# A change to a kernel

A Trainium2 kernel in Tile. Each change is traced through the code before it is run; then its result is given, and at the end why.

## The inputs

From the reference program:

~~~python
D_MODEL = 1024
BATCH = 1
SEQ = 512
DEPTH = 2
N_A = max(1, DEPTH // 2)
N_B = DEPTH - N_A
HGRN_HEADS = 8
HGRN_DK = D_MODEL // HGRN_HEADS
HGRN_DV = D_MODEL // HGRN_HEADS
HGRN_FDIM = HGRN_HEADS * HGRN_DK
HGRN_CHUNK = 16
SB_HEADS = 8
SB_HEAD_DIM = 128
SB_DIM = SB_HEADS * SB_HEAD_DIM
SB_QBLOCK = 128
PEER_HEADS = 4
PEER_NKEYS = 128
PEER_N = PEER_NKEYS * PEER_NKEYS
PEER_DK = 256
PEER_TOPK = 16
PEER_TOKEN_BLOCK = 128
NORM_EPS = 1e-6
DEPTH_2 = 1
H_A = 4
DK_A = 128
DV_A = 128
W_A = H_A * DV_A
CONV_W = 4
CHUNK = 64
H_B = 4
R_KV = 128
DV_B = 128
W_B = H_B * DV_B
H_IDX = 8
D_IDX = 64
TOPK_MAX = 256
Q_BLOCK = 128
N_BUCKETS = 32
MAX_EXACT = 16
MAX_DIST = 128
EPS = 1e-6
SPLITS = (3 * W_A, W_A, H_A, H_A, H_B * R_KV, R_KV, W_B, H_IDX * D_IDX, D_IDX, H_IDX)
SPLIT_OFFSETS = (3072 // 2, 2048, 2052, 2056, 2568, 2696, 3208, 3720, 3784)
D_IN = 3792
_drawn_inputs = setup_inputs
def setup_inputs(seed=0):
    out = dict(first_inputs(seed))
    for name, value in second_inputs(seed + 1).items():
        if name != "x":
            out[name + "_2"] = value
    return out
def setup_inputs(seed=0):
    import zlib
    import numpy as np
    out = dict(_drawn_inputs(seed))
    spreads = {}
    factors = {'norm_mix_g': 5.547,
     'norm_ffn_g': 11.333,
     'hgrn_lb_logits': 3.596,
     'hgrn_onorm_g': 7.281,
     'kv_ada_b': 5.399,
     'kv_norm_g': 7.911,
     'final_norm_g': 2.695,
     'b_ada_2': 4.402,
     'g_gdn_2': 27.914,
     'g_kv_2': 8.0,
     'rel_bias_2': 2.828,
     'g_post_2': 10.834}
    for name, (base, spread) in spreads.items():
        noise = np.random.default_rng([zlib.crc32(name.encode()), seed]).standard_normal(out[name].shape)
        drawn = base * np.exp(spread * noise) if base else spread * noise
        out[name] = __import__('jax').numpy.asarray(drawn.astype(out[name].dtype))
    for name, factor in factors.items():
        out[name] = (out[name] * factor).astype(out[name].dtype)
    return out
~~~

## The kernel

This version passes the check below. Parts that the changes do not touch are left out, as marked.

~~~python
import math
from contextlib import ExitStack
import numpy as np
import concourse.bass as bass
import concourse.tile as tile
from concourse import mybir
from concourse._compat import with_exitstack
F = mybir.dt.float32
BF = mybir.dt.bfloat16
I32 = mybir.dt.int32
U32 = mybir.dt.uint32
AF = mybir.ActivationFunctionType
OP = mybir.AluOpType
AX = mybir.AxisListType
PSUM = bass.MemoryType.PSUM
DRAM = bass.MemoryType.DRAM
D = 1024
KC = 8
NB = 4
EPS = 1e-6
NEG = -1e30
MARK = -3e38
GATHER_BUFS = 8
SPREAD = 1.05
UNITS = {(0, 0): 188, (0, 2): 226, (1, 0): 222, (1, 2): 373}
PACE = {(0, 0): 1.05, (0, 2): 1.05, (1, 0): 1.05, (1, 2): 1.1}
ADA_PACE = 1.0
W_BUFS = 4
ARENA = 15488
PE_SLOTS = {(0, 0): (8, 8), (0, 1): (16, 16), (0, 2): (14, 14), (0, 3): (12, 12),
            (1, 0): (12, 12), (1, 1): (12, 12), (1, 2): (10, 10), (1, 3): (4, 20)}
def constants():
    i = np.arange(128)
    r, c = i[:, None], i[None, :]
    f = lambda m: np.asarray(m, np.float32)
    one = np.ones((128, 128), np.float32)
    parts = [
        ("ident", f(r == c)),
        ("anti", f(r + c == 127)),
        ("ones", one),
        ("ntri", -f(r >= c)),
        ("nones", -one),
        ("before", f(r < c)),
    ]
    same = lambda n: (r // n) == (c // n)
    parts.append(("hg0", f(same(16) & (r <= c))))
    for lv, m in enumerate((16, 32, 64)):
        parts.append((f"hg{lv + 1}", f(same(2 * m) & (r % (2 * m) < m) & (c % (2 * m) >= m))))
    parts.append(("tri64", f(same(64) & (r <= c))))
    parts.append(("same64", f(same(64))))
    for lv, m in enumerate((1, 2, 4, 8, 16, 32)):
        parts.append((f"inv{lv}", f(same(2 * m) & (r % (2 * m) < m) & (c % (2 * m) >= m))))
    parts.append(("negm", np.where(c <= r, 0.0, NEG).astype(np.float32)))
    parts.append(("nafter", np.where(r >= c, NEG, 0.0).astype(np.float32)))
    parts.append(("scan", np.tile(f(np.arange(512) % 16 != 0), (128, 1))))
    parts.append(("iota", np.tile(f(np.arange(16)), (128, 1))))
    parts = dict(parts)
    at, cols = {}, 0
    order = ["ident", "ones", "iota", "hg0", "hg1", "hg2", "hg3", "scan", "ntri", "nones", "before", "nafter", "anti", "tri64",
             "same64", "inv0", "inv1", "inv2", "inv3", "inv4", "inv5", "negm"]
    for n in order:
        at[n] = (cols, parts[n].shape[1])
# ... lines 63 to 68 left out
    onehot = f(np.arange(32)[:, None] == bucket[None, :])
    return main, at, np.ascontiguousarray(onehot)
def interleave(*gens):
    live = list(gens)
    while live:
        for g in list(live):
            try:
                yield next(g)
            except StopIteration:
                live.remove(g)
def run(g):
    for _ in g:
        pass
@with_exitstack
def kernel_body(ctx: ExitStack, tc: tile.TileContext, a, at, out, dump=None, stop=None):
    nc = tc.nc
    ctx.enter_context(tc.manual_schedule(engines={mybir.EngineType.SP}))
    sb = ctx.enter_context(tc.tile_pool(name="sb", bufs=1))
    ps = ctx.enter_context(tc.tile_pool(name="ps", bufs=1, space=PSUM))
    dr = ctx.enter_context(tc.tile_pool(name="dr", bufs=1, space=DRAM))
    V, A, T, G, SP = nc.vector, nc.scalar, nc.tensor, nc.gpsimd, nc.sync
    def S(name, shape, dt=F, bufs=1, tag=None):
        if dump is not None:
            n = int(np.prod(shape[1:])) * (2 if dt == BF else 4)
            o = dump.get(tag or name, (0, 0))
            dump[tag or name] = (max(o[0], n), max(o[1], bufs))
        return sb.tile(list(shape), dt, name=name, tag=tag or name, bufs=bufs)
    def t2():
        return S("t2", [128, 512], bufs=10)
    def s1(n=1):
        return S("s1", [128, n], bufs=8, tag="s1" if n == 1 else f"s{n}")
    def mmt():
        return ps.tile([128, 512], F, name="mm", bufs=2)
    def axt():
        return ps.tile([128, 512], F, name="ax", bufs=2)
    def pot():
        return ps.tile([128, 512], F, name="po", bufs=2)
    LNEXP, SIGM, GELU = "natural_log_exp_and_others", "sigmoid_and_others", "gelu_and_others"
    SETS = {AF.Exp: LNEXP, AF.Ln: LNEXP, AF.Sigmoid: SIGM, AF.Gelu: GELU}
    table = {"set": None, "load": None, "ops": []}
    after = mybir.DependencyInfo(mybir.DependencyClass.NoSync, mybir.DependencyReason.DATA)
    def act(out_, in_, fn, **kw):
        s = SETS.get(fn)
        if s and table["set"] != s:
            ld = A.preload_act_table_set(s)
            for i in table["ops"]:
                tc.add_manual_dep(ld.ins, i.ins.name, after, reason="table")
            table.update(set=s, load=ld, ops=[])
        i = A.activation(out_, in_, fn, **kw)
        if s:
            tc.add_manual_dep(i.ins, table["load"].ins.name, after, reason="table")
            table["ops"].append(i)
    def mm(o, lhsT, rhs, start=True, stop=True, **kw):
        T.matmul(o, lhsT, rhs, start=start, stop=stop, **kw)
    def tt(o, x, y, op):
        V.tensor_tensor(o, x, y, op=op)
    def ts(o, x, s, op, s2=None, op2=None):
        if op2 is None:
            V.tensor_scalar(o, x, s, None, op0=op)
        else:
            V.tensor_scalar(o, x, s, s2, op0=op, op1=op2)
    def stt(o, x, s, y, op, op2, **kw):
        V.scalar_tensor_tensor(o, x, s, y, op0=op, op1=op2, **kw)
    def four(p):
        return p.rearrange("p (a b) -> p a b", a=4)
    def each(m):
        return m.unsqueeze(1).to_broadcast([128, 4, 128])
    def b3(ap, n):
        return ap.unsqueeze(2).to_broadcast([ap.shape[0], ap.shape[1], n])
    def piece(name, i):
        o, n = at["pieces"][name][i]
        t = S("w", [128, KC, 256], bufs=W_BUFS)[:, :, :n]
        SP.dma_start(t, a[name][o:o + 128 * KC * n].rearrange("(p k n) -> p k n", p=128, k=KC))
        return t
    def pieces_out(name):
        ts_ = []
        for i in range(4):
            t = S("w", [128, KC, 256], bufs=W_BUFS).rearrange("p a b -> p (a b)").rearrange("p (k n) -> p k n", k=4)
            SP.dma_start(t, a[name][i])
            ts_.append(t)
        return ts_
    def out_part(p, ws, half, xT, t0, ks, first=0, last=7):
        for k in ks:
            mm(p, xT[:, k, t0:t0 + 128], ws[2 * (k // 4) + half][:, k % 4], k == first, k == last)
    arena = S("arena", [128, ARENA])
    def AR(kb, *shape, dt=F):
        o, n = int(kb * 256), int(np.prod(shape))
        assert o + n <= ARENA, (kb, shape)
        v = arena[:, o:o + n]
        if dt != F:
            v = v.bitcast(dt)
        if len(shape) == 2:
            v = v.rearrange("p (a b) -> p a b", a=shape[0])
        elif len(shape) == 3:
            v = v.rearrange("p (a b c) -> p a b c", a=shape[0], b=shape[1])
        return v
    C = {}
    def load_constants(names, dst, q):
        c0 = at[names[0]][0]
        c1 = sum(at[names[-1]])
        q.dma_start(dst[:, :c1 - c0], a["cst"][:, c0:c1])
        for n in names:
            o, w = at[n]
            C[n] = dst[:, o - c0:o - c0 + w]
    eps = S("eps", [128, 1])
    one = S("one", [128, 1])
    H = [S(f"h{b}", [128, D]) for b in range(NB)]
    x_rows = a["x"].rearrange("o s d -> (o s) d")
    out_rows = out.rearrange("o s d -> (o s) d")
    cols = S("vcols", [128, at["ncols"]])
    SP.dma_start(cols, a["vec"])
    load_constants(["ident", "ones", "iota"], S("cst", [128, 272]), A)
    ident = C["ident"]
    SP.dma_start(H[0], x_rows[0:128])
    vecs = {n: cols[:, o:o + w] for n, (o, w) in at["vecs"].items()}
    def rms(src, n):
        junk = S("junk", [128, D], BF)
        v = S("rms", [128, 4], bufs=4)
        act(junk[:, :n], src, AF.Square, accum_out=v[:, 0:1])
        act(v[:, 1:2], v[:, 0:1], AF.Ln, scale=1.0 / n, bias=eps)
        act(v[:, 2:3], v[:, 1:2], AF.Exp, scale=-0.5)
        return v[:, 2:3]
    def norm_T(src, ga, sh, dst, t0, wide=None):
        r = rms(src, D)
        dg = S("dg" if wide is None else "dgv", [128, 128], bufs=3)
        ts(dg, ident, r, OP.mult)
        yield
        for half in range(2):
            p = mmt() if wide is None else wide[:, half * 512:half * 512 + 512]
            for j in range(4):
                k = 4 * half + j
                mm(p[:, j * 128:(j + 1) * 128], src[:, k * 128:(k + 1) * 128], dg)
            for j in range(4):
                k = 4 * half + j
                act(dst[:, k, t0:t0 + 128], p[:, j * 128:(j + 1) * 128], AF.Identity,
                    scale=ga[:, k:k + 1], bias=sh[:, k:k + 1])
            yield
    def projT(p, w, c0, n, xT, Tn):
        for k in range(KC):
            mm(p[:n, :Tn], w[:, k, c0:c0 + n], xT[:, k, :Tn], k == 0, k == KC - 1)
    def proj(p, w, n, xT, t0):
        for k in range(KC):
            mm(p[:, :n], xT[:, k, t0:t0 + 128], w[:, k, :n], k == 0, k == KC - 1)
    def add_gated(b, half, p, gate):
        sl = slice(half * 512, half * 512 + 512)
        tmp = t2()
        tt(tmp, p, gate[:, sl], OP.mult)
        tt(H[b][:, sl], H[b][:, sl], tmp, OP.add)
    def residual(w, xT, blks, gate):
        ws = pieces_out(w)
        for i, b in enumerate(blks):
            for half in range(2):
                p = mmt()
                for k in range(0, KC, 4):
                    out_part(p, ws, half, xT, i * 128, range(k, k + 4))
                    yield
                add_gated(b, half, p, gate)
                yield
    def ada(cact, name, i, bias, dst):
        acc = S("acc", [128, D], bufs=2)
        for k in range(KC):
            w = S("g", [128, D], bufs=GATHER_BUFS)
            SP.dma_start(w, a[name][i, k * 128:k * 128 + 128])
            if k:
                stt(acc, w, cact[:, k:k + 1], acc, OP.mult, OP.add)
            else:
                ts(acc, w, cact[:, 0:1], OP.mult)
            yield
        p = axt()
        for j in range(8):
            mm(p[:, j:j + 1], acc[:, j * 128:j * 128 + 128], one)
        tt(dst, p[:, :8], bias, OP.add)
        yield
    def spread(cols, dst):
        for half in range(2):
            p = axt()
            for j in range(4):
                dg = S("dg", [128, 128], bufs=3)
                ts(dg, ident, cols[:, 4 * half + j:4 * half + j + 1], OP.mult)
                mm(p[:, j * 128:(j + 1) * 128], C["ones"], dg)
            A.copy(dst[:, half * 512:half * 512 + 512], p)
            yield
    mods = {}
    def gain(dst, g, scale):
        stt(dst, scale, 1.0, g, OP.add, OP.mult)
    states = AR(16, 8, 128)
    scm = [AR(20 + 2 * i, 4, 128) for i in range(2)]
    turn = {}
    def rot(name, kb, each, n, *shape):
        i = turn[name] = (turn.get(name, -1) + 1) % n
        return AR(kb + i * each, *shape)
    def hgrn_proj(hp, hT, got):
        w = piece("hgrn_w_in", 8 + hp)
        vn = rot("vn", 24, 2, 2, 2, 256)
        p = mmt()
        for i in range(2):
            proj(p[:, i * 256:i * 256 + 256], w, 256, hT, i * 128)
            yield
        A.copy(vn.rearrange("p a b -> p (a b)"), p)
        raw = []
        for part, nm, kb in ((1, "sf", 36), (0, "qs", 28), (3, "gs", 32)):
            w = piece("hgrn_w_in", 4 * part + hp)
            d = rot(nm, kb, 2, 2, 512)
            p = mmt()
            for hh in range(2):
                projT(p[:, hh * 256:hh * 256 + 256], w, hh * 128, 128, hT, 256)
                yield
            A.copy(d, p)
            raw.append(d)
        sf, qs, gs = raw
        sq, sg = t2(), t2()
        act(sf, sf, AF.Sigmoid)
        act(sq, qs, AF.Sigmoid)
        act(sg, gs, AF.Sigmoid)
        tt(qs, qs, sq, OP.mult)
        for hh in range(2):
            c = slice(hh * 256, hh * 256 + 256)
            h = 2 * hp + hh
            stt(gs[:, c], gs[:, c], vecs["onorm"][:, h:h + 1], sg[:, c], OP.mult, OP.mult)
        yield
        got.append((hp, qs, gs, sf, vn))
    def hgrn_pair(d, blks, og):
        hp, qd, gs, fg, vn = d
        lf, kk, cum, en = t2(), t2(), t2(), t2()
        for hh in range(2):
            c = slice(hh * 256, hh * 256 + 256)
            h = 2 * hp + hh
            ts(fg[:, c], fg[:, c], lb1[:, h:h + 1], OP.mult, lb0[:, h:h + 1], OP.add)
        act(lf, fg, AF.Ln)
        ts(kk, fg, -1.0, OP.mult, 1.0, OP.add)
        yield
        V.tensor_tensor_scan(cum, C["scan"], lf, 0.0, op0=OP.mult, op1=OP.add)
        yield
        ec = lf
        act(ec, cum, AF.Exp)
        act(en, cum, AF.Exp, scale=-1.0)
        yield
        tt(qd, qd, ec, OP.mult)
        kd = kk
        tt(kd, kk, en, OP.mult)
        kx = en
        e = [ec.rearrange("p (c t) -> p c t", t=16)[:, :, 15]]
        tt(kx.rearrange("p (c t) -> p c t", t=16), kd.rearrange("p (c t) -> p c t", t=16), b3(e[0], 16), OP.mult)
        el = S("el", [128, 28], bufs=4)
        yield
        sc = scm[hp % 2]
        cs = [slice(j * 128, j * 128 + 128) for j in range(4)]
        for lv in range(4):
            p = axt()
            for c in cs:
                mm(p[:, c], (kd if lv == 0 else kx)[:, c], qd[:, c])
            V.copy_predicated(sc, each(C[f"hg{lv}"].bitcast(U32)), four(p))
            if lv:
# ... lines 322 to 330 left out
                tt(nx, ev[:, :, 0], ev[:, :, 1], OP.mult)
                e.append(nx)
            yield
        upd = [i for i, b in enumerate(blks) if b < NB - 1]
        pt = axt()
        for hh in range(2):
# ... lines 337 to 339 left out
        for hh in range(2):
            c = slice(hh * 256, hh * 256 + 128 * len(upd))
            A.copy(kn[:, c], pt[:, c])
        yield
        pu = axt()
# ... lines 345 to 349 left out
        for i, b in enumerate(blks):
            for hh in range(2):
# ... lines 352 to 355 left out
                if b == 0:
                    A.copy(states[:, h, :], pu[:, c])
                elif i in upd:
                    stt(states[:, h, :], states[:, h, :], e[3][:, 2 * hh + i:2 * hh + i + 1], pu[:, c], OP.mult, OP.add)
            yield
        sq, rn = kk, lf
        act(sq, po, AF.Square)
        p = axt()
        mm(p, C["ones"], sq)
        yield
        act(rn, p, AF.Ln, scale=1.0 / 128, bias=eps)
        act(rn, rn, AF.Exp, scale=-0.5)
        yield
        tt(sq, po, rn, OP.mult)
        tt(og[:, 2 * hp:2 * hp + 2].rearrange("p a b -> p (a b)"), sq, gs, OP.mult)
        yield
    def hgrn(blks, hT, og, hook=None):
        got = []
        yield from hgrn_proj(0, hT, got)
        for hp in range(4):
            now, nxt = got, []
            gens = [hgrn_pair(d, blks, og) for d in now]
            if hp < 3:
                gens.append(hgrn_proj(hp + 1, hT, nxt))
            yield from interleave(*gens)
            got = nxt
            if hook and hp == 2:
                yield from hook()
    def norm_blocks(blks, ga, sh, dst):
        for i, b in enumerate(blks):
            yield from norm_T(H[b], ga, sh, dst, i * 128)
    skT = {}
    def load_subkeys(l):
        skT[l] = S("skT", [128, 8, 128])
        A.dma_start(skT[l], a["peer_subkeys"][l])
    routed = {}
    def top16(src, w, best, idx):
        V.max(best[:, 0:8], src)
        V.max_index(idx[:, 0:8], best[:, 0:8], src)
        V.match_replace(w, best[:, 0:8], src, MARK)
        V.max(best[:, 8:16], w)
        V.max_index(idx[:, 8:16], best[:, 8:16], w)
    def route_q(l, blks, xTs, qTs, then=None):
        ws = [piece("peer_w_q", 4 * l + q) for q in range(4)]
        for b in blks:
            yield from norm_T(H[b], mods[f"A2{l}"], mods[f"sh2{l}"], xTs[b], 0)
            for half in range(2):
                p = mmt()
                for j in range(4):
                    projT(p[:, j * 128:(j + 1) * 128], ws[2 * half + j // 2], j % 2 * 128, 128, xTs[b], 128)
                    yield
                A.copy(qTs[b][:, 4 * half:4 * half + 4].rearrange("p a b -> p (a b)"), p)
            if then:
                yield from then(b)
    def natural(xT):
        xn = S("xn", [128, D], bufs=2)
        for half in range(2):
            p = axt()
            for j in range(4):
                T.transpose(p[:, j * 128:(j + 1) * 128], xT[:, 4 * half + j], ident)
            A.copy(xn[:, half * 512:half * 512 + 512], p)
            yield
        return xn
    def route_pick(l, b, qT, xT, kb, m=4):
        s = S("rs", [128, 4, 2, 16])
        si = S("ri", [128, 4, 2, 16], U32)
        sf = S("rf", [128, 4, 2, 16])
        best = S("rb", [128, 4, 16])
        flat_ = S("rl", [128, 4, 16], U32)
        fi, ff, ef = S("rfi", [128, 4, 16], U32), S("rff", [128, 4, 16]), S("ref", [128, 2, 4, 16])
        idx = S("idx", [128, 4, 16], I32, bufs=2)
        gt = S("gt", [128, 4, 16], bufs=2)
        cand = AR(kb, 4, 16, 16)
        xn = None
        for h0 in range(0, 4, m):
            hs = slice(h0, h0 + m)
            for h1 in range(h0, h0 + m, 2):
                p = axt()
                js = range(2 * min(2, m))
                for j in js:
                    mm(p[:, j * 128:(j + 1) * 128], qT[:, 2 * h1 + j], skT[l][:, 2 * h1 + j])
                yield
                for j in js:
                    w = rot("rw", kb + 4, 1, 2, 256)
                    h = h1 + j // 2
                    top16(p[:, j * 128:(j + 1) * 128], w[:, :128], s[:, h, j % 2], si[:, h, j % 2])
                    yield
            tt(cand[:, hs], s[:, hs, 0].unsqueeze(3).to_broadcast([128, m, 16, 16]),
               s[:, hs, 1].unsqueeze(2).to_broadcast([128, m, 16, 16]), OP.add)
            V.tensor_copy(sf[:, hs], si[:, hs])
            yield
            for h in range(h0, h0 + m):
                w = rot("rw", kb + 4, 1, 2, 256)
                top16(cand[:, h].rearrange("p a b -> p (a b)"), w, best[:, h], flat_[:, h])
                yield
            for part in range(2):
                if part == 0:
                    ts(fi[:, hs], flat_[:, hs], 4, OP.logical_shift_right)
                else:
                    ts(fi[:, hs], flat_[:, hs], 15, OP.bitwise_and)
                V.tensor_copy(ff[:, hs], fi[:, hs])
                oh = cand[:, hs]
# ... lines 458 to 464 left out
            ex = ff[:, hs]
            ts(ex, ef[:, 0, hs], 128.0, OP.mult, float(l * 16384), OP.add)
            tt(idx[:, hs], ex, ef[:, 1, hs], OP.add)
            yield
            if xn is None:
                xn = yield from natural(xT)
        tt(gt, best, best[:, :, 0:1].to_broadcast([128, 4, 16]), OP.subtract)
        act(gt, gt, AF.Exp)
# ... lines 473 to 476 left out
        tt(gt, gt, b3(sm, 16), OP.mult)
        routed[l, b] = (idx.rearrange("p a b -> p (a b)"), gt.rearrange("p a b -> p (a b)"), xn)
        yield
    WAIT = object()
    finished = set()
    def after_peer(l, b):
        while (l, b) not in finished:
            yield WAIT
    u_rows = a["peer_u"].rearrange("l n d -> (l n) d")
    v_rows = a["peer_v"].rearrange("l n d -> (l n) d")
    def gather(rows, idx, e):
        t = S("g", [128, D], bufs=GATHER_BUFS)
        G.indirect_dma_start(out=t, out_offset=None, in_=rows,
                             in_offset=bass.IndirectOffsetOnAxis(ap=idx[:, e:e + 1], axis=0))
        return t
    def peer(l, b, g2):
        idx, gt, xn = routed[l, b]
        npe = PE_SLOTS[l, b]
        on_pe = [((e % 32 + 1) * n) // 32 > (e % 32 * n) // 32 for n in npe for e in range(32)]
# ... lines 496 to 499 left out
        for e in range(64):
            t = gather(u_rows, idx, e)
            stt(junk, t, 1.0, xn, OP.mult, OP.mult, accum_out=hid[:, e:e + 1])
            if e % 32 == 31:
                g = slice(e - 31, e + 1)
# ... lines 505 to 508 left out
        vp = ps.tile([128, D], F, name="vp", bufs=1) if npe else None
        first_d, first_p, left = True, True, npe
        for e in range(64):
            t = gather(v_rows, idx, e)
            if on_pe[e]:
                dg = S("dgv", [128, 128], bufs=3)
                act(dg, ident, AF.Copy, scale=w[:, e:e + 1])
                left -= 1
                for half in range(2):
                    sl = slice(half * 512, half * 512 + 512)
                    mm(vp[:, sl], dg, t[:, sl], first_p, left == 0)
                first_p = False
            elif first_d:
                ts(acc, t, w[:, e:e + 1], OP.mult)
                first_d = False
            else:
                stt(acc, t, w[:, e:e + 1], acc, OP.mult, OP.add)
            yield
# ... lines 527 to 530 left out
        finished.add((l, b))
    kT = AR(0, 8, 512)
    vN = AR(16, NB, D)
    def keys_values(blks, hT):
        n = len(blks)
        Tn = 128 * n
        c0 = blks[0] * 128
        for q in range(4):
            w = piece("kv_w", q)
            for jj in range(2):
                p = mmt()
                projT(p, w, jj * 128, 128, hT, Tn)
                A.copy(kT[:, 2 * q + jj, c0:c0 + Tn], p[:, :Tn])
                yield
        for half in range(2):
            ws = [piece("kv_w", 4 + 2 * half + q) for q in range(2)]
            for i, b in enumerate(blks):
                p = mmt()
                for q in range(2):
                    proj(p[:, q * 256:(q + 1) * 256], ws[q], 256, hT, i * 128)
                    yield
                A.copy(vN[:, b, half * 512:half * 512 + 512], p)
                yield
    def queries(blks, hT, qT):
        Tn = 128 * len(blks)
        for q in range(4):
            w = piece("sb_w_q", q)
            for jj in range(2):
                p = mmt()
                projT(p, w, jj * 128, 128, hT, Tn)
                act(qT[:, 2 * q + jj, :Tn], p[:, :Tn], AF.Copy, scale=128 ** -0.5)
                yield
    def stick_head(b, h, q, o):
        n = b + 1
        N = 128 * n
# ... lines 566 to 593 left out
    def stick(blks, qT, oT):
        for i, b in enumerate(blks):
            for h in range(0, 8, 2):
                c = slice(i * 128, i * 128 + 128)
                yield from interleave(*[stick_head(b, hh, qT[:, hh, c], oT[:, hh, c]) for hh in (h, h + 1)])
# ... lines 599 to 601 left out
    def chain(*makes):
        for m in makes:
            yield from m()
    def flat(t):
        return t.rearrange("p a b -> p (a b)")
    def second_setup():
# ... lines 608 to 632 left out
        scr = dr.tile([4, 640], F, name="bscr")
        A.dma_start(scr, row)
        R = AR(34, 4, 512)
# ... lines 636 to 645 left out
    def second_norm(b, t0, hT):
        r = rms(H[b], D)
        stt(H[b], H[b], r, sec["fg"], OP.mult, OP.mult)
        yield
        wide = ps.tile([128, D], F, name="vp", bufs=1) if b == NB - 1 else None
        yield from norm_T(H[b], mods["A2nd"], mods["sh2nd"], hT, t0, wide)
    def by_heads(hT, Tn, first):
        m = min(512 // Tn, 4)
        p = None
        for j in range(4):
            if j % 2 == 0:
                w = piece("w_in_2", first + j // 2)
            if j % m == 0:
                p = mmt()
            projT(p[:, j % m * Tn:(j % m + 1) * Tn], w, j % 2 * 128, 128, hT, Tn)
            yield (slice(j + 1 - m, j + 1), p[:, :m * Tn]) if (j + 1) % m == 0 else None
# ... lines 662 to 679 left out
    def second_silu(Tn, cv):
        for j in range(0, 12, 512 // Tn):
            x = flat(cv[:, j:j + 512 // Tn])
            sg = t2()
            act(sg, x, AF.Sigmoid)
            tt(x, x, sg, OP.mult)
        yield
    def second_small(b, t0, hT, d):
        p = mmt()
        proj(p, d["w"], 144, hT, t0)
        nat = d["nat"] = S("nat", [128, 144], bufs=2)
        A.copy(nat, p[:, :144])
        yield
    def second_shared(b, d):
        nat = d["nat"]
        r = rms(nat[:, 0:128], 128)
        stt(ckn[:, b, :], nat[:, 0:128], r, sec["gkv"], OP.mult, OP.mult)
        yield
        p = axt()
        T.transpose(p[:, :128], ckn[:, b, :], ident)
        A.copy(ckT[:, b * 128:b * 128 + 128], p[:, :128])
        yield
    def second_index(c0, Tn, hT, iqT):
        w = piece("w_in_2", 15)
        p = mmt()
        projT(p, w, 0, 128, hT, Tn)
        A.copy(ikT[:, c0:c0 + Tn], p[:, :Tn])
        yield
        for r in by_heads(hT, Tn, 12):
            if r:
                A.copy(flat(iqT[:, r[0]]), r[1])
            yield
    def second_gates(Tn, hT, gz, zbs):
        for dst, at_ in ((gz, 6), (zbs, 10)):
            for r in by_heads(hT, Tn, at_):
                if r:
                    A.copy(flat(dst[:, r[0]]), r[1])
                yield
    def gates_silu(Tn, gz, zbs):
        m = 512 // Tn
        for dst in (gz, zbs):
            for j in range(0, 4, m):
                x = flat(dst[:, j:j + m])
                sg = t2()
                act(sg, x, AF.Sigmoid)
                if dst is gz:
                    stt(x, x, vecs["g_gdn"], sg, OP.mult, OP.mult)
                else:
                    tt(x, x, sg, OP.mult)
        yield
    def dsa_choose(b, d, iqT):
        N = 128 * (b + 1)
# ... lines 732 to 735 left out
        for h0 in range(0, 8, wide):
            if wide == 2:
                p = ps.tile([128, D], F, name="vp", bufs=1)
# ... lines 739 to 766 left out
    def dsa_attend(b, d, qbT, zbs, mix):
        N = 128 * (b + 1)
# ... lines 769 to 809 left out
        act(l4, l4, AF.Exp, scale=-1.0)
        act(l4, l4, AF.Ln, bias=one)
# ... lines 812 to 841 left out
    def gdn(b, d, cv, gz, mix):
# ... lines 843 to 887 left out
        for lv in range(6):
# ... lines 889 to 901 left out
            Y = four(t2())
# ... lines 903 to 917 left out
        act(flat(wT), p, AF.Copy, scale=-1.0)
# ... lines 919 to 921 left out
        for c in range(2):
# ... lines 923 to 929 left out
            for h in range(4):
                mm(four(po)[:, h, r], gst[:, h], q[:, h, r], True, False)
                mm(four(po)[:, h, r], vn[r, h], aT[r, h, r], False, True)
            if b < NB - 1 or c == 0:
                p = axt()
                for h in range(4):
# ... lines 936 to 944 left out
        yield
        act(sq, p, AF.Ln, scale=1.0 / 128, bias=eps)
        act(sq, sq, AF.Exp, scale=-0.5)
        yield
        tt(sq, po, sq, OP.mult)
        while not d.get("gates"):
            yield
        tt(mix[:, 0:4], four(sq), gz, OP.mult)
        yield
    def second_out(b, t0, mix, ws):
        pp = []
        if b == NB - 1:
            v2 = ps.tile([128, D], F, name="vp", bufs=1)
            pp = [v2[:, 0:512], v2[:, 512:1024]]
            for ks in ((4, 5, 6, 7), (0, 1, 2, 3)):
                for half in range(2):
                    out_part(pp[half], ws, half, mix, t0, ks, 4, 3)
                    yield
        else:
            for half in range(2):
                p = mmt()
                out_part(p, ws, half, mix, t0, range(KC))
                yield
                pp.append(p)
        m = len(pp)
        w = D // m
# ... lines 971 to 975 left out
        V.tensor_reduce(r, ss, axis=AX.X, op=OP.add)
        act(r, r, AF.Ln, scale=1.0 / D, bias=eps)
        act(r, r, AF.Exp, scale=-0.5)
        yield
        for i, p in enumerate(pp):
# ... lines 981 to 986 left out
    left = []
    def second(blks):
        n = len(blks)
        Tn = 128 * n
        hT, mix = AR(22.5, KC, Tn), AR(22.5 if n == 2 else 26.5 if blks[0] < NB - 1 else 38.5, KC, Tn)
        cv, qbT, gz, zbs = AR(30.5, 12, Tn), AR(42.5, 4, Tn), AR(46.5, 4, Tn), AR(50.5, 4, Tn)
        iqT = AR(54.5 if n == 2 else 36.5, 4, Tn)
        ds = [{} for _ in blks]
        t0s = [128 * i for i in range(n)]
        each_ = list(zip(blks, t0s, ds))
        def of(t, t0):
            return t[:, :, t0:t0 + 128]
        def small():
            for b, t0, d in each_:
                yield from second_norm(b, t0, hT)
            w = piece("w_in_2", 14)
            for b, t0, d in each_:
                d["w"] = w
                yield from second_small(b, t0, hT, d)
        def index():
            yield from second_index(blks[0] * 128, Tn, hT, iqT)
            for b, t0, d in each_:
                yield from second_shared(b, d)
        def conv():
            yield from second_conv(Tn, hT, cv)
            yield from second_silu(Tn, cv)
        def query():
            for r in by_heads(hT, Tn, 8):
                if r:
                    A.copy(flat(qbT[:, r[0]]), r[1])
                yield
        def gates():
            yield from second_gates(Tn, hT, gz, zbs)
        def silu():
            if n == 1:
                while "inverse" not in ds[0]:
                    yield
            yield from gates_silu(Tn, gz, zbs)
            for d in ds:
                d["gates"] = True
        def delta():
            for b, t0, d in each_:
                yield from gdn(b, d, of(cv, t0), of(gz, t0), of(mix, t0))
        def attend():
            for b, t0, d in each_:
                yield from dsa_attend(b, d, of(qbT, t0), of(zbs, t0), of(mix, t0))
        def choose():
            yield from interleave(*[dsa_choose(b, d, of(iqT, t0)) for b, t0, d in each_])
        yield from small()
        if n == 1:
            yield from gdn_pre(blks[0], ds[0])
        if n == 2:
            yield from index()
            yield from interleave(choose(), chain(conv, query, gates, silu))
            yield from interleave(delta(), attend())
        else:
            if blks[0] < NB - 1:
                yield from conv()
                yield from interleave(delta(), chain(index, gates, silu, choose, query, attend))
                left.append((blks[0], 0, mix))
                return
            yield from conv()
            yield from interleave(delta(), chain(index, lambda: interleave(choose(), chain(gates, silu, query)), attend))
        ws = pieces_out("w_out_2")
        for b, t0, x in left + [(b, t0, mix) for b, t0, _ in each_]:
            yield from second_out(b, t0, x, ws)
    V.memset(eps, EPS)
    V.memset(one, 1.0)
    for t in scm:
        V.memset(t, 0.0)
    for b in range(1, NB):
        A.dma_start(H[b], x_rows[b * 128:(b + 1) * 128])
    load_constants(["hg0", "hg1", "hg2", "hg3", "scan"], AR(40, 1024), A)
    load_subkeys(0)
    cacts = {}
    for nm in ("c", "c_2"):
        t = S("ca" + nm, [128, KC])
        act(t, vecs[nm], AF.Sigmoid)
        tt(t, t, vecs[nm], OP.mult)
        cacts[nm] = t
    lb0, lb1 = S("lb0", [128, 8]), S("lb1", [128, 8])
    mx = s1(8)
    tt(mx, vecs["lb"][:, 0:8], vecs["lb"][:, 8:16], OP.max)
    tt(lb0, vecs["lb"][:, 0:8], mx, OP.subtract)
    tt(lb1, vecs["lb"][:, 8:16], mx, OP.subtract)
    act(lb0, lb0, AF.Exp)
    act(lb1, lb1, AF.Exp)
    tt(lb1, lb1, lb0, OP.add)
    V.reciprocal(lb1, lb1)
    tt(lb0, lb0, lb1, OP.mult)
    ts(lb1, lb0, -1.0, OP.mult, 1.0, OP.add)
    def ada_l(l, parts):
        names = ["sh1", "sc1", "g1", "sh2", "sc2", "g2"]
        for p in parts:
# ... lines 1081 to 1084 left out
            if p in ("sc1", "sc2"):
                n = f"A{p[2]}{l}"
                g = vecs["norm_mix_g" if p == "sc1" else "norm_ffn_g"][:, 8 * l:8 * l + 8]
                gain(cols, g, cols)
                mods[n] = cols
            mods[f"{p}{l}"] = cols
    def ada_other(w, i, cact, bias, name):
        cols = S("m" + name, [128, 8])
        yield from ada(cact, w, i, bias[:, 8 * i:8 * i + 8], cols)
        mods[name] = cols
    def ada_rest():
        yield from ada_l(0, ["g1", "sh2", "sc2", "g2"])
        yield from ada_l(1, ["sh1", "sc1", "g1", "sh2", "sc2", "g2"])
        for i, name in enumerate(("shkv", "Akv")):
            yield from ada_other("kv_ada_w", i, cacts["c"], vecs["kv_ada_b"], name)
        gain(mods["Akv"], vecs["kv_norm_g"], mods["Akv"])
        for i, name in enumerate(("sh2nd", "A2nd", "gcol")):
            yield from ada_other("w_ada_2", i, cacts["c_2"], vecs["b_ada_2"], name)
        gain(mods["A2nd"], vecs["g_pre"], mods["A2nd"])
        tt(mods["gcol"], mods["gcol"], vecs["g_post"], OP.mult)
        mods["ada"] = True
    def row(tag, name):
        t = S(tag, [128, D], bufs=1)
        yield from spread(mods[name], t)
        mods[name + "row"] = t
    def hgrn_stage(blks, hook=None):
        hT, og = AR(0, KC, 256), AR(8, KC, 256)
        yield from norm_blocks(blks, mods["A10"], mods["sh10"], hT)
        yield from hgrn(blks, hT, og, hook)
    def hgrn_end(blks):
        yield from residual("hgrn_w_out", AR(8, KC, 256), blks, mods["g10row"])
    def queries_of(l, blks, kx, kq, then=None):
        xTs = {b: AR(kx + 4 * i, KC, 128) for i, b in enumerate(blks)}
        qTs = {b: AR(kq + 4 * i, KC, 128) for i, b in enumerate(blks)}
        yield from route_q(l, blks, xTs, qTs, then)
    def pick(l, b, kq, kx, kb, m=4):
        i = b % 2
        yield from route_pick(l, b, AR(kq + 4 * i, KC, 128), AR(kx + 4 * i, KC, 128), kb, m)
    def stick_stage(blks):
        hT, qT = AR(32, KC, 256), AR(40, KC, 256)
        yield from norm_blocks(blks, mods["Akv"], mods["shkv"], hT)
        yield from keys_values(blks, hT)
        yield from norm_blocks(blks, mods["A11"], mods["sh11"], hT)
        yield from queries(blks, hT, qT)
        yield from stick(blks, qT, qT)
        yield from residual("sb_w_out", qT, blks, mods["g11row"])
    def stick_setup():
        load_constants(["ntri", "nones", "before", "nafter"], AR(48, 512), A)
        yield
    def subkeys(l):
        load_subkeys(l)
        yield
    def merge(main, side, total, pace):
        n = 256
        count = done = 0
        for _ in main:
            done += 1
            want = min(done * pace / n, 1.0) * total
            while side and count < want:
                step = next(side, side)
                if step is side:
                    side = None
                elif step is WAIT:
                    break
                else:
                    count += 1
        for _ in side or ():
            count += 1
        return count
    def dumpH():
        for b in range(NB):
            SP.dma_start(out_rows[b * 128:(b + 1) * 128], H[b])
    def prologue(rest):
        def until(name):
            while name not in mods:
                next(rest)
        early = {}
        def begin():
            ws = pieces_out("hgrn_w_out")
            v2 = ps.tile([128, D], F, name="vp", bufs=1)
            early.update(ws=ws, p=[v2[:, 0:512], v2[:, 512:1024], mmt(), mmt()])
            for i in range(4):
                out_part(early["p"][i], ws, i % 2, AR(8, KC, 256), i // 2 * 128, range(6))
                yield
        yield from hgrn_stage([0, 1], begin)
        until("g10")
        yield from row("g1row", "g10")
        for i in range(4):
            out_part(early["p"][i], early["ws"], i % 2, AR(8, KC, 256), i // 2 * 128, (6, 7))
            add_gated(i // 2, i % 2, early["p"][i], mods["g10row"])
            yield
        until("A20")
        yield from queries_of(0, [0, 1], 0, 8, lambda b: pick(0, b, 8, 0, 44, 1 if b == 0 else 4))
        until("g20")
        yield from row("g2row", "g20")
    run(ada_l(0, ["sh1", "sc1"]))
    rest = ada_rest()
    steps = 0
    for _ in prologue(rest):
        steps += 1
        for _ in range(int(steps * ADA_PACE) - int((steps - 1) * ADA_PACE)):
            next(rest, None)
    if stop == "h0":
        for _ in rest:
            pass
        return dumpH()
    run(rest)
    units = {"prologue": steps}
    beside = {
        (0, 0): [lambda: hgrn_stage([2, 3]), lambda: hgrn_end([2, 3]), lambda: queries_of(0, [2, 3], 0, 8),
                 lambda: pick(0, 2, 8, 0, 44), lambda: pick(0, 3, 8, 0, 44)],
        (0, 2): [stick_setup, lambda: row("g1row", "g11"), lambda: stick_stage([0, 1]), lambda: subkeys(1),
                 lambda: queries_of(1, [0, 1], 32, 40), lambda: pick(1, 0, 40, 32, 50), lambda: pick(1, 1, 40, 32, 50)],
        (1, 0): [lambda: stick_stage([2, 3]), lambda: queries_of(1, [2, 3], 32, 40),
                 lambda: pick(1, 2, 40, 32, 50), lambda: pick(1, 3, 40, 32, 50)],
        (1, 2): [second_setup, lambda: row("g1row", "gcol"), lambda: second([0, 1]), lambda: after_peer(1, 2), lambda: second([2])],
    }
    for l in range(2):
        for b in (0, 2):
            if b == 0 and l == 1:
                run(row("g2row", "g21"))
            g2 = mods[f"g2{l}row"]
            main = chain(lambda: peer(l, b, g2), lambda: peer(l, b + 1, g2))
            units[l, b] = merge(main, chain(*beside[l, b]), UNITS[l, b], PACE[l, b])
            if stop == f"p{l}{b}":
                return dumpH()
    with tc.manual_schedule(engines={mybir.EngineType.SP, mybir.EngineType.PE}):
        run(second([3]))
    if dump is not None:
        dump["units"] = units
PIECES = {n: [(c, c + 256) for c in range(0, w, 256)] for n, w in (
    ("hgrn_w_in", 4096), ("kv_w", 2 * D), ("sb_w_q", D), ("peer_w_q", D))}
PIECES["w_in_2"] = [(c, c + 256) for c in (0, 256, 512, 768, 1024, 1280, 1536, 1792, 2056, 2312, 2696, 2952, 3208, 3464)]
PIECES["w_in_2"] += [(2568, 2696, 2048, 2056, 3784, 3792), (3720, 3784, 3720, 3784)]
def lay(inputs):
    v = {n: np.asarray(x) for n, x in inputs.items()}
    at = {"pieces": {}, "vecs": {}}
    for n, cuts in PIECES.items():
        parts, o = [], 0
        at["pieces"][n] = []
        for w in v[n].reshape(-1, D, v[n].shape[-1]):
            for cs in cuts:
                t = np.concatenate([w[:, c0:c1] for c0, c1 in zip(cs[::2], cs[1::2])], 1)
                parts.append(t.reshape(KC, 128, -1).transpose(1, 0, 2).reshape(-1))
                at["pieces"][n].append((o, t.shape[1]))
                o += parts[-1].size
        v[n] = np.concatenate(parts)
# ... lines 1232 to 1234 left out
    for n in ("hgrn_w_out", "sb_w_out", "w_out_2"):
        v[n] = v[n].reshape(2, 4, 128, 2, 512).transpose(0, 3, 2, 1, 4).reshape(4, 128, 4, 512)
    v["peer_subkeys"] = v["peer_subkeys"].reshape(2, 8, 128, 128).transpose(0, 3, 1, 2)
    cols, o = [], 0
    for n, src in (("c", "c"), ("c_2", "c_2"), ("norm_mix_g", "norm_mix_g"), ("lb", "hgrn_lb_logits"),
                   ("onorm", "hgrn_onorm_g"), ("norm_ffn_g", "norm_ffn_g"), ("kv_ada_b", "kv_ada_b"),
                   ("kv_norm_g", "kv_norm_g"), ("b_ada_2", "b_ada_2"), ("g_pre", "g_pre_2"), ("ada_b", "ada_b"),
                   ("g_post", "g_post_2"), ("conv", "conv_w_2"), ("g_gdn", "g_gdn_2")):
        cols.append(v.pop(src).reshape(-1, 128).T)
        at["vecs"][n] = (o, cols[-1].shape[1])
        o += cols[-1].shape[1]
# ... lines 1246 to 1248 left out
    at.update(places)
    return v, at
def build(nc, inputs, **kw):
    v, at = lay(inputs)
    arrays = {}
    args = {}
    for name, x in v.items():
        x = arrays[f"in_{name}_dram"] = np.ascontiguousarray(x)
        args[name] = nc.dram_tensor(f"in_{name}_dram", x.shape, mybir.dt.from_np(x.dtype), kind="ExternalInput").ap()
    out = nc.dram_tensor("out_0_dram", (1, 512, D), F, kind="ExternalOutput").ap()
    with tile.TileContext(nc, schedule_with_timeline_sim=True) as tc:
        kernel_body(tc, args, at, out, **kw)
    return arrays
def kernel(**inputs):
    import concourse.bacc as bacc
    from concourse.bass_utils import run_bass_kernel_spmd
    nc = bacc.Bacc("TRN2", target_bir_lowering=False, num_devices=1)
    arrays = build(nc, inputs)
    r = run_bass_kernel_spmd(nc, [arrays], core_ids=[0])
    return r.results[0]["out_0_dram"]
~~~

## The check

Each version is built for the chip and then run in the instruction-level simulator with its race detector on. The run must end, and the outputs must be finite and agree with the reference within bounds. A version can fail by a data race, a semaphore race, a deadlock, NaN or inf, wrong values, a read of memory that it has not written, or a refusal by the build. The simulator fills memory that was never written with NaN and refuses most reads of bytes that still belong to an earlier tile. Tile gives a tile its slot at its first write; tiles of one tag take their slots in the order in which the code first writes them, while other ready work may be reordered; a deadlock over slots is found when the kernel is built. The race detector takes semaphore waits and drains, with what follows from them, as order. Queue order serves between TensorE's matmuls and transposes, except in the row-tile case below; on another engine it does not order a compute instruction's write after an earlier compute instruction's read, whatever the distance. It also counts as data races, when nothing orders them, two engines on one PSUM bank and 32-partition quadrant, reads included; two matmuls from different row tiles of one tiling mode into one bank and quadrant; and two Pool instructions in which different Q7 cores both read or both write the same 16 partitions, the cores being counted from each operand's start partition. A wait on an engine's compute instruction covers its earlier compute instructions. Most reads of SBUF or PSUM bytes last written under another tensor's name are refused, padding included.

## Change 1, to the kernel above

~~~diff
--- before.py
+++ after.py
@@ -20,12 +20,16 @@
 EPS = 1e-6
 NEG = -1e30
 MARK = -3e38
-GATHER_BUFS = 8
+GATHER_BUFS = 10
 SPREAD = 1.05
 UNITS = {(0, 0): 188, (0, 2): 226, (1, 0): 222, (1, 2): 373}
 PACE = {(0, 0): 1.05, (0, 2): 1.05, (1, 0): 1.05, (1, 2): 1.1}
-ADA_PACE = 1.0
-W_BUFS = 4
+ADA_PACE = 0.97
+ADA_HOLD = 8
+W_BUFS = 3
+KEEP_BUFS = 2
+KEEPN = 0
+KEEP = [set(), {("hgrn_w_in", 8), ("kv_w", 0), ("w_in_2", 0)}, {("hgrn_w_in", 8), ("hgrn_w_in", 4), ("kv_w", 0), ("kv_w", 1), ("w_in_2", 0), ("w_in_2", 1)}][KEEPN]
 ARENA = 15488
 PE_SLOTS = {(0, 0): (8, 8), (0, 1): (16, 16), (0, 2): (14, 14), (0, 3): (12, 12),
             (1, 0): (12, 12), (1, 1): (12, 12), (1, 2): (10, 10), (1, 3): (4, 20)}
@@ -135,9 +139,15 @@
         return m.unsqueeze(1).to_broadcast([128, 4, 128])
     def b3(ap, n):
         return ap.unsqueeze(2).to_broadcast([ap.shape[0], ap.shape[1], n])
+    kept = {}
     def piece(name, i):
+        if (name, i) in kept:
+            return kept[name, i]
         o, n = at["pieces"][name][i]
-        t = S("w", [128, KC, 256], bufs=W_BUFS)[:, :, :n]
+        keep = (name, i) in KEEP
+        t = S("keep" if keep else "w", [128, KC, 256], bufs=KEEP_BUFS if keep else W_BUFS)[:, :, :n]
+        if keep:
+            kept[name, i] = t
         SP.dma_start(t, a[name][o:o + 128 * KC * n].rearrange("(p k n) -> p k n", p=128, k=KC))
         return t
     def pieces_out(name):
@@ -224,11 +234,12 @@
                     yield
                 add_gated(b, half, p, gate)
                 yield
+    loads = [SP]
     def ada(cact, name, i, bias, dst):
         acc = S("acc", [128, D], bufs=2)
         for k in range(KC):
             w = S("g", [128, D], bufs=GATHER_BUFS)
-            SP.dma_start(w, a[name][i, k * 128:k * 128 + 128])
+            loads[-1].dma_start(w, a[name][i, k * 128:k * 128 + 128])
             if k:
                 stt(acc, w, cact[:, k:k + 1], acc, OP.mult, OP.add)
             else:
@@ -293,9 +304,9 @@
         for hh in range(2):
             c = slice(hh * 256, hh * 256 + 256)
             h = 2 * hp + hh
-            ts(fg[:, c], fg[:, c], lb1[:, h:h + 1], OP.mult, lb0[:, h:h + 1], OP.add)
+            act(fg[:, c], fg[:, c], AF.Identity, scale=lb1[:, h:h + 1], bias=lb0[:, h:h + 1])
         act(lf, fg, AF.Ln)
-        ts(kk, fg, -1.0, OP.mult, 1.0, OP.add)
+        act(kk, fg, AF.Identity, scale=-1.0, bias=one)
         yield
         V.tensor_tensor_scan(cum, C["scan"], lf, 0.0, op0=OP.mult, op1=OP.add)
         yield
@@ -372,6 +383,11 @@
     def hgrn(blks, hT, og, hook=None):
         got = []
         yield from hgrn_proj(0, hT, got)
+        if hook:
+            load_constants(["hg0", "hg1", "hg2", "hg3", "scan"], AR(40, 1024), SP)
+            load_subkeys(0, SP)
+            for b in range(2, NB):
+                SP.dma_start(H[b], x_rows[b * 128:(b + 1) * 128])
         for hp in range(4):
             now, nxt = got, []
             gens = [hgrn_pair(d, blks, og) for d in now]
@@ -385,10 +401,10 @@
         for i, b in enumerate(blks):
             yield from norm_T(H[b], ga, sh, dst, i * 128)
     skT = {}
-    def load_subkeys(l):
+    def load_subkeys(l, q=A):
         skT[l] = S("skT", [128, 8, 128])
-        A.dma_start(skT[l], a["peer_subkeys"][l])
-    routed = {}
+        q.dma_start(skT[l], a["peer_subkeys"][l])
+    routed, ready = {}, {}
     def top16(src, w, best, idx):
         V.max(best[:, 0:8], src)
         V.max_index(idx[:, 0:8], best[:, 0:8], src)
@@ -399,14 +415,18 @@
         ws = [piece("peer_w_q", 4 * l + q) for q in range(4)]
         for b in blks:
             yield from norm_T(H[b], mods[f"A2{l}"], mods[f"sh2{l}"], xTs[b], 0)
-            for half in range(2):
+            def half(i):
                 p = mmt()
                 for j in range(4):
-                    projT(p[:, j * 128:(j + 1) * 128], ws[2 * half + j // 2], j % 2 * 128, 128, xTs[b], 128)
+                    projT(p[:, j * 128:(j + 1) * 128], ws[2 * i + j // 2], j % 2 * 128, 128, xTs[b], 128)
                     yield
-                A.copy(qTs[b][:, 4 * half:4 * half + 4].rearrange("p a b -> p (a b)"), p)
+                A.copy(qTs[b][:, 4 * i:4 * i + 4].rearrange("p a b -> p (a b)"), p)
+                ready[l, b] = 2 * i + 2
+            yield from half(0)
             if then:
-                yield from then(b)
+                yield from interleave(half(1), then(b))
+            else:
+                yield from half(1)
     def natural(xT):
         xn = S("xn", [128, D], bufs=2)
         for half in range(2):
@@ -428,6 +448,8 @@
         cand = AR(kb, 4, 16, 16)
         xn = None
         for h0 in range(0, 4, m):
+            while ready[l, b] < h0 + m:
+                yield
             hs = slice(h0, h0 + m)
             for h1 in range(h0, h0 + m, 2):
                 p = axt()
@@ -1054,10 +1076,7 @@
     V.memset(one, 1.0)
     for t in scm:
         V.memset(t, 0.0)
-    for b in range(1, NB):
-        A.dma_start(H[b], x_rows[b * 128:(b + 1) * 128])
-    load_constants(["hg0", "hg1", "hg2", "hg3", "scan"], AR(40, 1024), A)
-    load_subkeys(0)
+    A.dma_start(H[1], x_rows[128:256])
     cacts = {}
     for nm in ("c", "c_2"):
         t = S("ca" + nm, [128, KC])
@@ -1161,6 +1180,7 @@
         early = {}
         def begin():
             ws = pieces_out("hgrn_w_out")
+            loads.append(A)
             v2 = ps.tile([128, D], F, name="vp", bufs=1)
             early.update(ws=ws, p=[v2[:, 0:512], v2[:, 512:1024], mmt(), mmt()])
             for i in range(4):
@@ -1182,7 +1202,7 @@
     steps = 0
     for _ in prologue(rest):
         steps += 1
-        for _ in range(int(steps * ADA_PACE) - int((steps - 1) * ADA_PACE)):
+        for _ in range(int(max(steps - ADA_HOLD, 0) * ADA_PACE) - int(max(steps - 1 - ADA_HOLD, 0) * ADA_PACE)):
             next(rest, None)
     if stop == "h0":
         for _ in rest:
@@ -1208,8 +1228,7 @@
             units[l, b] = merge(main, chain(*beside[l, b]), UNITS[l, b], PACE[l, b])
             if stop == f"p{l}{b}":
                 return dumpH()
-    with tc.manual_schedule(engines={mybir.EngineType.SP, mybir.EngineType.PE}):
-        run(second([3]))
+    run(second([3]))
     if dump is not None:
         dump["units"] = units
 PIECES = {n: [(c, c + 256) for c in range(0, w, 256)] for n, w in (
~~~

### Trace

1. The diff, in order.
 - Constants: `GATHER_BUFS` 8→10 (tag "g"), `W_BUFS` 4→3 (tag "w"), `ADA_PACE` 0.97, `ADA_HOLD`, and `KEEPN = 0`, so `KEEP` is `set()`.
 - `piece`: dictionary `kept` and a tag "keep".
 - `ada`: loads go to `loads[-1]`, SP first, then A.
 - `hgrn_pair`: two `ts` become ScalarE `Identity` on `fg` and `kk`.
 - `hgrn`: with a hook, SP loads hg0..scan into `AR(40, 1024)`, the subkeys, and `H[2]`, `H[3]`.
 - `route_q` / `route_pick`: `half(i)`, `ready`, and interleaving of half 1 with `then`.
 - Setup: of `H[1]` to `H[3]`, only `H[1]` is still loaded early.
 - `begin`: `loads.append(A)`.
 - Prologue pacing holds 8 steps.
 - `run(second([3]))` loses the manual PE order.

2. Space. "g" grows by 2 × 4096 bytes a partition. "w" loses one tile of 8 × 256 × 4 = 8192 bytes. The net is 0. With `KEEP` empty, `(name, i) in KEEP` is never true, so "keep" gets no tile and `kept` stays empty. No growth.

3. The ScalarE replacements. `act(fg[:, c], ..., AF.Identity, scale=lb1[:, h:h + 1], bias=lb0[:, h:h + 1])` uses [128,1] SBUF operands. The Trainium skill gives ACTIVATE as func(scale·in + bias), scale and bias being immediates or per-partition pointers. That equals fg·lb1 + lb0. `kk` becomes −fg + 1 with `one` set by `V.memset(one, 1.0)`. `Identity` is absent from `SETS`, so no table load is requested; `norm_T` uses the same function. The values agree.

4. Moved loads. Do any reads precede them? `C["hg0"]` and `C["scan"]` are read in `hgrn_pair`, whose body runs only after the `if hook:` block, since generators execute at their first `next`. The second `hgrn_stage([2, 3])` has no hook and finds `C` filled; `AR(40, 1024)` covers KiB 40 to 44, and the picks there start at 44. `H[2]` is first read in `hgrn_stage([2, 3])`, beside `peer(0, 0)`, later. `skT[0]` is first read in `route_pick`. Each write is under the same tile name, ahead of the read.

5. `ready`. `half(0)` sets 2 before `then(b)` is entered, so no key is missing. With m=1, a 2 is enough at h0=0 (2<1) and at h0=1 (2<2): both tests are false. At h0=2, a `ready` still at 2 would yield until `half(1)` sets 4, and `interleave` drives both. With m=4, 2<4 yields likewise. Picks called outside `then` find 4. The Python side terminates.

6. `ADA_HOLD`. `max(steps - ADA_HOLD, 0)` delays `rest`; `until` pulls whatever is required, and `run(rest)` finishes it. No module is read before its name is set.

7. `W_BUFS = 3` against code that keeps four "w" tiles. `pieces_out` loads `ws[0..3]` through SP, which is in manual order. The DMA of `ws[3]` needs a slot, and the earliest candidates are the slots of `ws[0]`, `ws[1]` and `ws[2]`, each free only after its last reader. Each user must be tested.

8. `residual`, blocks i=0,1. (0, half 0) reads ws[0], ws[2], and `add_gated` frees its "mm" slot at once. (0, half 1) starts with ws[1] and stalls on ws[3]. (1, half 0) takes the freed "mm" slot, reads ws[0], ws[2], and finishes. Then ws[0] is free and ws[3] loads. PE is outside the manual engines here, so the matmuls can be reordered. This closes.

9. `route_q`. b0 half 1 starts on ws[2], holding one "mm" slot while waiting for ws[3]. The two norm tiles of b1 and its half 0 pass one after another through the other "mm" slot, since each is evacuated alone by `act` or `A.copy`. That ends ws[0]'s readers. In the prologue, `pick` for b0 blocks on "ax" at its head 2, but b1's norm and half 0 use "mm" and "dg", not "ax". This closes too.

10. `begin`. i=0 and i=1 write the two banks of `vp`, i=2 and i=3 write "mm". ws[0] ends with i=2's k 0–3, since `(6, 7)` reads ws[2] and ws[3] only. i=2 does not wait for i=1. ws[3] loads.

11. `second([0, 1])`. It calls `ws = pieces_out("w_out_2")`, with `left` empty, then `second_out` for b=0 and b=1. Both have b < NB−1, so each runs `for half in range(2): p = mmt(); out_part(p, ws, half, mix, t0, range(KC))` and `pp.append(p)`. "mm" has `bufs=2`.
 - b=0 half 0: first "mm" slot; reads ws[0] (k 0–3) and ws[2] (k 4–7).
 - b=0 half 1: second "mm" slot; k 0–3 read ws[1], then k=4 needs ws[3].
 - ws[3] needs one of the three "w" slots. ws[0] and ws[2] are still to be read by b=1 half 0, ws[1] by b=1 half 1.
 - b=1 half 0 needs an "mm" slot.

12. Can b=0 half 0 give up its "mm" slot early, as in `residual`? After both halves, `V.tensor_reduce(r, ss, ...)` combines the per-half sums; `act(r, r, AF.Ln, ...)` and `AF.Exp` follow, then `for i, p in enumerate(pp):` uses each PSUM tile again with the norm. Lines 971–975 and 981–986 are left out, but the printed loop takes p after r, and r covers both halves. So the slot of half 0 awaits half 1.

13. Could another order evade this? Tiles of one tag are first written in code order, so b=1 half 0 cannot precede b=0 half 1 in taking an "mm" slot. Freed from queue order, PE still has no bank for b=1. The circle is: b=0 half 1 → ws[3] → release of ws[0] (or ws[1], ws[2]) → b=1's matmuls → an "mm" slot → the end of b=0 → b=0 half 1. With four "w" slots ws[3] had its own slot and no circle existed.

14. `second([3])`, briefly. Block 2 holds both "mm" tiles, but block 3 uses `vp`: half 0 takes ws[2] then ws[0] there and releases ws[0], so ws[3] can load. Dropping the PE manual order leaves data dependencies intact.

15. Ada loads on A: the "g" tiles keep their code order and each DMA is tracked as its tile's writer, so changing queue leaves no unordered read.

16. Weighing: steps 2–6, 8–10, 14 and 15 give no fault. Step 11 is a slot circle on every schedule, in `second([0, 1])`, and slot deadlocks are found at build. The forecast is a deadlock, with the residual doubt in the hidden lines of `second_out`.

Verdict before the run: it deadlocks (chance of passing: 8 in 100).

### Result

The version deadlocked.

~~~text
DeadlockException: Deadlock detected!
Tile w_12175 (needed by I-12176, InstDMACopy from kernel.py::157) is waiting for a slot of tag 'w' (without tag= or offset=, a tile's tag is its name) of pool 'sb' (bufs=3); all of that tag's slots are held by w_12169, w_12171, w_12173.
Tile mm_12227 (needed by I-12228, InstMatmult from kernel.py::126) is waiting for a slot of tag 'mm' (without tag= or offset=, a tile's tag is its name) of pool 'ps' (bufs=2); all of that tag's slots are held by mm_12177, mm_12191.
Tile g_13241 (needed by I-13244, InstDMACopy from kernel.py::511) is waiting for a slot of tag 'g' (without tag= or offset=, a tile's tag is its name) of pool 'sb' (bufs=10); all of that tag's slots are held by g_13085, g_13101, g_13112, g_13134, g_13157, g_13167, g_13181, g_13196, g_13221, g_13233.
If the tiles on a line above must be live at the same time, raise bufs= for their tag or give some of them another tag.
  line 1285, in kernel: arrays = build(nc, inputs)
  line 1278, in build: with tile.TileContext(nc, schedule_with_timeline_sim=True) as tc:
~~~

## Trying a fix

Steps 11 to 13 found it: w_12175 is ws[3], blocked by w_12169, w_12171 and w_12173; mm_12227 is block 1's first bank, blocked by mm_12177 and mm_12191. Loading weights per block ends ws[0] with half 0, keeping W_BUFS = 3 and GATHER_BUFS = 10.

~~~diff
--- before.py
+++ after.py
@@ -1070,6 +1070,6 @@
             yield from conv()
             yield from interleave(delta(), chain(index, lambda: interleave(choose(), chain(gates, silu, query)), attend))
-        ws = pieces_out("w_out_2")
         for b, t0, x in left + [(b, t0, mix) for b, t0, _ in each_]:
+            ws = pieces_out("w_out_2")
             yield from second_out(b, t0, x, ws)
     V.memset(eps, EPS)
~~~

Half 0 of each block needs only ws[0] and ws[2]; its end frees ws[0] for ws[3], so half 1 can finish without the next block. Block 3's half 0 takes ws[2] first and is its only reader, so ws[3] can load into that slot. No space is added, only a second load of the weights. The waiting gather should follow once second moves. A race or another circle hidden so far is the remaining risk. Chance of passing: 80 in 100.

The patched version passed the check.

The run confirms that loading the weights per block removes the circle; the patched version was not run on a chip. The patch cures the fault and keeps the rest of the change. It gives up sharing one load of `w_out_2` between two blocks, both in `second([0, 1])` and in `second([3])`, where `left` brings block 2. That second call had no shown fault, so its reload is not proven necessary. `W_BUFS = 4` would give ws[3] its own slot again, but it needs the 8192 bytes a partition that the change gave to the two added "g" slots.

## Why change 1 failed

The rule is that Tile gives the slots of a tag in first-write order and stops the build when the waits for slots form a circle. It comes from the terms of the check. Before the change, `W_BUFS = 4` gave each of the four tiles of `pieces_out` its own slot, so two blocks could share one set of weights although both "mm" tiles stay held until a block's end.

On a chip. The build stops while the instructions are being ordered, so no program exists and nothing reaches a chip.

The trace in hindsight. No step decided this alone: step 11 found the place and step 13 closed the circle, and both hold.

Step 12 rested partly on left-out lines of `second_out` and said so. The message does not name `second_out`, but a patch to the loop over `second_out` alone let the build finish, which bears out the place. The patched version also passed with the four-tile users of steps 8, 9 and 10 still on three slots, so their closing holds. Step 14's claim about `second([3])` was not run as it stood, because the patched version loads the weights again for block 3. The "g" line of the message was not foreseen; it went with the circle. No second fault showed.

To carry over. When a tag's `bufs` is lowered below the number of its tiles that one helper loads together, check each caller for whether at least one earlier tile can finish all its reads before the tile that waits for a slot is read. No earlier tile can if each still has a reader that needs a slot, here in PSUM, that is held until the waiting tile has been read.
